# A change to a kernel

A Trainium2 kernel in raw Bass. Each change is traced through the code before it is run; then its result is given, and at the end why.

## The inputs

From the reference program:

~~~python
D_MODEL = 1024
BATCH = 1
SEQ = 512
DEPTH = 1
CHUNK = 64
D_MIX = D_MODEL
D_SSM = D_MIX // 2
D_ATT = D_MIX - D_SSM
SSM_GROUP = 16
N_SSM_GROUPS = D_SSM // SSM_GROUP
SSM_STATE = 64
HEAD_DIM = 64
N_HEADS = D_ATT // HEAD_DIM
LEFT_CHUNKS = 8
BAND = (LEFT_CHUNKS + 1) * CHUNK
MAX_REL = 128
D_FF = -(-8 * D_MODEL // (3 * 256)) * 256
D_IN = D_SSM + 3 * D_ATT
EPS = 1e-6
DT_MIN = 1e-3
DT_MAX = 1e-1
DEPTH_2 = 4
N_MIXERS = 3
SB_HEAD_DIM = 128
SB_HEADS = D_MODEL // SB_HEAD_DIM
DIFF_HALF_DIM = 128
DIFF_HEADS = D_MODEL // (2 * DIFF_HALF_DIM)
MEM_HEAD_DIM = 64
MEM_HEADS = 4
MEM_LEN = 256
MEM_WIDTH = MEM_HEADS * MEM_HEAD_DIM
MIX_WIDTH = D_MODEL
IN_WIDTH = 3 * MIX_WIDTH + MEM_WIDTH
OUT_IN_WIDTH = MIX_WIDTH + MEM_WIDTH
CONV_WIDTH = 3
D_FF_2 = -(-8 * D_MODEL // (3 * 256)) * 256
BLOCK_Q = 128
N_DIFF = (DEPTH_2 + 1) // 3
N_CONV = DEPTH_2 // 3
NORM_EPS = 1e-6
HEAD_NORM_EPS = 1e-5
LAMBDA_STD = 0.1
_drawn_inputs = setup_inputs
def setup_inputs(seed=0):
    out = dict(first_inputs(seed))
    for name, value in second_inputs(seed + 1).items():
        if name != "x":
            out[name + "_2"] = value
    return out
def setup_inputs(seed=0):
    import zlib
    import numpy as np
    out = dict(_drawn_inputs(seed))
    spreads = {}
    factors = {'ssm_lam_re': 8.0,
     'ssm_b_glu': 6.737,
     'lam_k1_2': 8.0,
     'g_diff_head_2': 4.678,
     'g_mem_2': 8.0,
     'g_final_2': 2.741}
    for name, (base, spread) in spreads.items():
        noise = np.random.default_rng([zlib.crc32(name.encode()), seed]).standard_normal(out[name].shape)
        drawn = base * np.exp(spread * noise) if base else spread * noise
        out[name] = __import__('jax').numpy.asarray(drawn.astype(out[name].dtype))
    for name, factor in factors.items():
        out[name] = (out[name] * factor).astype(out[name].dtype)
    return out
~~~

## The kernel

This version passes the check below. Parts that the changes do not touch are left out, as marked.

~~~python
import math
from contextlib import ExitStack
import concourse.bass as bass
from concourse import mybir
F32 = mybir.dt.float32
F32R = mybir.dt.float32r
ALU = mybir.AluOpType
ACT = mybir.ActivationFunctionType
AX = mybir.AxisListType
P = 128
T = 512
TT = T // P
D = 1024
KD = D // P
# ... lines 15 to 17 left out
GRP, HG, NS = 32, 16, 64
ST = GRP * NS // P
NH1, DH1 = 8, 64
MAXREL = 128
NL = 4
# ... lines 23 to 27 left out
UNIT = 2048
# ... lines 29 to 35 left out
L_V, L_O, L_GU, L_DN = 9, 13, 21, 43
# ... lines 37 to 65 left out
def at_slot(table, s, after=0):
# ... lines 67 to 85 left out
def build(nc, A, out, ext_dram):
    with ExitStack() as ctx:
        sems = {}
        def S(name):
            if name not in sems:
                sems[name] = ctx.enter_context(nc.semaphore(name))
            return sems[name]
        top = [1152]
        def at(name, offset, shape, dt=F32):
            return nc.alloc_sbuf_tensor_at(name, shape, dt, offset=offset)
# ... lines 96 to 101 left out
        hh = at("hh", H0, [P, KD, T], F32R)
        hl = at("hl", H0 + KD * T * 4, [P, KD, T], F32R)
# ... lines 104 to 107 left out
        whi = at("whi", WH0, [P, 2, UNIT], F32R)
        wh8 = at("wh8", WH0, [P, 8, BANK], F32R)
        WL0 = place(2 * UNIT * 4)
        wlo = at("wlo", WL0, [P, 2, UNIT], F32R)
# ... lines 112 to 137 left out
        rstdc = at("rstdc", place(TT * 4), [P, TT])
# ... lines 139 to 151 left out
        skew = nc.dram_tensor("bias_skew", (NH1, P, 640), F32, kind="Internal").ap()
# ... lines 153 to 186 left out
        QKV2 = A0 + 10 * 2 * T * 4
# ... lines 188 to 206 left out
        def bank(b, w=BANK, off=0):
            return ps[:, b * BANK + off:b * BANK + off + w]
# ... lines 209 to 214 left out
        STREAMED = 10
# ... lines 216 to 244 left out
        w_in2 = [A["w_in_2"][l].rearrange("(k p) n -> p k n", p=P) for l in range(NL)]
# ... lines 246 to 250 left out
        hi_made, lo_made, unit_used = S("hi_made"), S("lo_made"), S("unit_used")
        acc_free = S("acc_free")
# ... lines 253 to 266 left out
        def evictions(l):
            return L_O if l == 2 else 2 + 2 * (L_O - 2)
        def g_in(l):
            return G_L0 + sum(evictions(m) + 22 for m in range(l))
        def g_gu(l):
# ... lines 272 to 279 stand in the diff
                n -= max(0, min(u - u1 - 2, 20))
            return n
        def u_layer(l):
            return U_L0 + PER_LAYER * l
# ... lines 284 to 303 left out
        bsb = [rstd, sqacc]
        hacc = at("hacc", GS0, [P, T])
        hrst = at("hrst", GS0 + 2048, [P, T])
        yg = at("yg", H0 + 24576, [P, 4, T])
        gh = at("gh", A0, [P, 4, T], F32R)
        gl = at("gl", A0 + 8192, [P, 4, T], F32R)
        sig = at("sig", H0 + 16384, [P, 4, T])
# ... lines 311 to 316 stand in the diff
        WIDE = ZK[3]
        sticks_hi = at("sticks_hi", TMP + 10272, [P, WIDE], F32R)
        sticks_lo = at("sticks_lo", US0, [P, WIDE], F32R)
        sticks_t = at("sticks_t", TMP + 10272 + 4 * WIDE, [P, ZW - WIDE])
# ... lines 321 to 344 left out
        def _(sp):
            x_rows = A["x"][0].rearrange("(t p) d -> p t d", p=P)
            sp.dma_start(xtok[:, :, 0:256], x_rows[:, :, 0:256]).then_inc(S("x_part0"), 16)
            def load(slot, kn, cn, src, need):
                dst = raw[:, slot, 0:kn * cn].rearrange("p (k n) -> p k n", n=cn)
                if need is not None:
                    sp.wait_ge(lo_made, need)
                sp.dma_start(dst, src).then_inc(loaded[slot], 16)
            def pair_loop(n, u0, kn, cn, src_of, peel=0, per=2):
                def turn(i):
                    where, need = [], []
                    for j in range(per):
                        w, k0, kk, c0, step = src_of(j)
                        where.append((w, k0, kk, c0 + step * i if isinstance(i, int) else sp.snap(i * step + c0)))
                        u = u0 + j
                        if isinstance(i, int):
                            v = u + per * i - 1
                            need.append(v if v > 0 else None)
                        else:
                            need.append(sp.snap(i * per + (u - 1)))
                    for j in range(per):
                        w, k0, kk, off = where[j]
                        load((u0 + j) % 2, kk, cn, w[:, k0:k0 + kk, bass.ds(off, cn)], need[j])
                loop(sp, n, turn, peel)
# ... lines 369 to 373 left out
            for half in range(2):
                dst = raw[:, 0, UNIT // 2 * half:UNIT // 2 * half + UNIT // 2].rearrange("p (k n) -> p k n", n=256)
                sp.dma_start(dst, w_in1[:, 4 * half:4 * half + 4, 0:256]).then_inc(loaded[0] if half else S("half_loaded"), 16)
# ... lines 377 to 422 left out
            def bias(h):
                if h >= 2:
                    sp.wait_ge(S("a1_s"), 4 * (h - 1))
                else:
                    sp.wait_ge(acc_free, 6)
                    sp.wait_ge(S("const_r"), 2)
                near = bass.AP(tensor=skew.tensor, offset=640 * P * h + 127, ap=[[639, P], [1, 448]])
                last = bass.AP(tensor=skew.tensor, offset=640 * P * h + 639 * 64 + 575, ap=[[639, 64], [1, 64]])
                sp.dma_start(bsb[h % 2][:, 0:448], near).then_inc(S(f"bias{h % 2}"), 16)
                sp.dma_start(bsb[h % 2][64:128, 448:512], last).then_inc(S(f"bias{h % 2}"), 16)
            def out1_unit(j):
                k0, c0 = 4 * (1 - j // 2), 512 * (j in (0, 3))
                load((U_OUT1 + j) % 2, 4, 512, w_out1[:, k0:k0 + 4, c0:c0 + 512], U_OUT1 + j - 1)
            bias(0)
            bias(1)
            load(U_GLU % 2, 4, 512, w_glu[:, 0:4, :], U_GLU - 1)
# ... lines 439 to 447 left out
            for l in range(NL):
                for j in range(2):
                    u = U_KV + 2 * l + j
                    load(u % 2, KD, 256, w_kv2[l][:, :, 256 * j:256 * j + 256], u - 1)
# ... lines 452 to 458 stand in the diff
            def store(t, d):
                sp.dma_start(out_rows[:, t:t + 2, 512 * d:512 * d + 512], otok[:, t:t + 2, 512 * d:512 * d + 512]).then_inc(S("stored"), 16)
            sp.wait_ge(S("out_first"), 1)
# ... lines 462 to 472 left out
        def _(pool):
# ... lines 474 to 493 left out
            def link(ins):
                chain[0] += 1
                ins.then_inc(S("pool_chain"), 1)
# ... lines 497 to 580 left out
            for n in range(4):
# ... lines 582 to 586 left out
                if n == 1:
                    for r in range(2):
                        pool.wait_ge(unit_used, 7)
                        g.memset(st[r][:, :, :, 0:1], 0.0).then_inc(S("pool_set"), 1)
                    pool.wait_ge(acc_free, 6)
# ... lines 592 to 600 left out
        def _(act):
            a = nc.scalar
            def high(slot, load_need, used_need, n=UNIT):
                act.wait_ge(loaded[slot], load_need)
                if used_need is not None:
                    act.wait_ge(unit_used, used_need)
                a.activation(whi[:, slot, 0:n], raw[:, slot, 0:n], ACT.Copy).then_inc(hi_made, 1)
            def ahead(u0, i=0, per=0, j=0):
                v = u0 + j + 2
                if isinstance(i, int):
                    v += per * i
                    if v < UNITS:
                        high(v % 2, 16 * (v // 2 + 1), v - 1, width(v))
                else:
                    high(v % 2, i * (8 * per) + 16 * (v // 2 + 1), i * per + (v - 1))
# ... lines 616 to 627 left out
            def norm(r, b=6):
                act.wait_ge(ssum_done, r)
                sums_of = bank(b + 1, TT)
                if b == 6 and r > 2:
# ... lines 632 to 634 left out
                    act.wait_ge(S("sq_total"), TT * ((r - 1) // 2))
                    sums_of = sq_total[:, :]
                a.activation(sd[:, :], sums_of, ACT.Sqrt, bias=epsc[:, :], scale=1.0 / D).then_inc(sd_ready, 1)
# ... lines 638 to 646 left out
            def act_high(s, u0, d):
                if d == 4:
                    act.wait_ge(unit_used, u0 + 22)
# ... lines 650 to 654 left out
            def high_half(u, half, sem):
                w = slice(UNIT // 2 * half, UNIT // 2 * half + UNIT // 2)
                act.wait_ge(loaded[u % 2], 16 * (u // 2 + 1))
                act.wait_ge(unit_used, u - 1)
                a.activation(whi[:, u % 2, w], raw[:, u % 2, w], ACT.Copy).then_inc(sem, 1)
# ... lines 660 to 669 left out
            def seven(s, u0, gc, i, j):
                p, first = u0 % 2, isinstance(i, int) and i == 0 and j == 0
                last = isinstance(i, int) and i == STREAMED - 1 and j == 1
# ... lines 673 to 780 left out
            def first_high(f):
                act.wait_ge(S("x_tr"), f + 1)
                a.activation(hh[:, f, :], bank((4, 5, 6, 7, 2, 3, 4, 5)[f]), ACT.Identity, scale=col(C_MIX1 + f)).then_inc(h_hi, 1)
            first_high(0)
            act.wait_ge(S("half_loaded"), 16)
            a.activation(whi[:, 0, 0:UNIT // 2], raw[:, 0, 0:UNIT // 2], ACT.Copy).then_inc(S("half_hi"), 1)
# ... lines 787 to 789 left out
            a.activation(whi[:, 0, UNIT // 2:UNIT], raw[:, 0, UNIT // 2:UNIT], ACT.Copy).then_inc(hi_made, 1)
# ... lines 791 to 804 left out
            a.activation(sd[:, :], sums[:, 0, :], ACT.Sqrt, bias=epsc[:, :], scale=1.0 / D).then_inc(sd_ready, 1)
# ... lines 806 to 820 left out
            for u in range(7):
# ... lines 822 to 830 left out
                if u == 4:
                    act.wait_ge(S("rows_tr"), 4)
                    a.activation(ut[:, :, :].rearrange("p i c -> p (i c)"), bank(4, 4 * BANK), ACT.Copy).then_inc(S("ut_ready"), 1)
                    for half in range(2):
                        if half:
                            ahead(5)
                        act.wait_ge(S("bl_tr"), half + 1)
# ... lines 838 to 854 left out
            def tap_rows(half):
                act.wait_ge(S("k_added"), half + 1)
                taps = bank(4, 2 * BANK).rearrange("p (i n) -> p i n", i=8)
                for q in range(4):
                    rows = slice(32 * (3 - q), 32 * (3 - q) + 32)
                    a.activation(tm[rows, 8 * half:8 * half + 8, 32 * q:P], taps[rows, :, 0:P - 32 * q], ACT.Copy).then_inc(S("t_rows"), 1)
# ... lines 861 to 874 left out
            act.wait_ge(unit_used, 8)
# ... lines 876 to 934 left out
            for c in range(4):
                if c < 3:
                    act.wait_ge(S("glu_done"), c + 1)
                else:
                    act.wait_ge(unit_used, U_GLU + 1)
# ... lines 940 to 956 left out
            def memory_norm():
                act.wait_ge(S("mem_loaded"), 16)
                for t in range(2):
                    a.activation(gs[:, :, :].rearrange("p a n -> p (a n)"), mtok[:, t, :], ACT.Square,
                                 accum_out=sums[:, 0, t:t + 1]).then_inc(S("token_sq"), 1)
                    act.wait_ge(S("token_sq"), TT + t + 1)
                a.activation(rec[:, 0, 0:2], sums[:, 0, 0:2], ACT.Sqrt, bias=epsc[:, :], scale=1.0 / D).then_inc(S("mem_sd"), 1)
            swiglu(0, U_GU1, G_GU1, 1, memory_norm)
            def kv_out(n):
                act.wait_ge(unit_used, U_KV + n + 1)
# ... lines 967 to 1009 left out
                for h in at_slot(MPV, s, 1):
                    if h % 2:
                        memory_high(l, h // 2)
# ... lines 1013 to 1019 stand in the diff
                        a.activation(qk_hi[:, m, :], b[h // 2 % 2][:, h % 2, :], ACT.Copy).then_inc(S("qk_hi"), 1)
# ... lines 1021 to 1027 stand in the diff
                for h in at_slot(KZ, s):
                    act.wait_ge(S("k_z"), NH2 * idx + h + 1)
                    a.activation(rest[:, 0:ZW], ps[:, 0:ZW], ACT.Sigmoid, scale=-1.0).then_inc(S("k_sigmoid"), 1)
                    a.activation(stick[:, :], ps[:, 0:ZW], ACT.Sigmoid).then_inc(S("k_sigmoid"), 1)
                for h in at_slot(KPV, s, 1):
                    act.wait_ge(S("k_o"), NH2 * idx + h + 1)
                    a.activation(act2[:, h, 0, :], bank(3), ACT.Copy).then_inc(mix_hi, 1)
                for h in at_slot(KTURN, s):
                    n = NH2 * idx + h
# ... lines 1037 to 1070 left out
            def slot_step(l, s):
                memory_slot(l, s)
                if l == 1:
                    differential_slot(s)
                else:
                    stick_slot(l // 3, s)
# ... lines 1077 to 1081 left out
            for l in range(NL):
                u0 = u_layer(l)
                norm(3 + 2 * l)
                ahead(u0)
                if l == 2:
                    for n in range(L_O):
                        if n:
                            ahead(u0 + n)
                        memory_step(n)
                        conv_step(n)
                    conv_step(L_O)
                    for j in range(2):
                        ahead(u0 + L_O + j)
                else:
# ... lines 1096 to 1103 stand in the diff
                        slot_step(l, 4 * L_O + 2 * j)
                        slot_step(l, 4 * L_O + 2 * j + 1)
                for p in range(4):
                    for j in (range(2, 3), range(3, 4), range(4, 7), range(7, 8))[p]:
                        ahead(u0 + L_O + j)
# ... lines 1109 to 1111 left out
            sums_of = ps[:, 0:4 * BANK].rearrange("p (t n) -> p t n", t=TT)[:, :, 0:1]
            a.activation(sd[:, :].rearrange("p (t n) -> p t n", n=1), sums_of, ACT.Sqrt, bias=epsc[:, :], scale=1.0 / D).then_inc(sd_ready, 1)
            act.wait_ge(rstd_ready, 34)
            act.wait_ge(S("out_half"), 4)
            a.activation(otok[:, 1, 0:512], otok[:, 1, 0:512], ACT.Copy, scale=rstdc[:, 1:2]).then_inc(S("out_second"), 1)
            act.wait_ge(S("out_turned"), 1)
            for t in range(3):
                a.activation(otok[:, t, 512:1024], bank(4 + t), ACT.Copy, scale=rstdc[:, t:t + 1]).then_inc(S("out_second"), 1)
        @block.vector
        def _(dve):
            v = nc.vector
            chain = [0]
            def link(ins):
                chain[0] += 1
                ins.then_inc(S("vec_chain"), 1)
                dve.wait_ge(S("vec_chain"), chain[0])
            def low(u, i=0, per=0):
                if isinstance(i, int):
                    u += per * i
                    if u >= UNITS:
                        return
                    dve.wait_ge(hi_made, plain_units(u) + 1)
                else:
                    dve.wait_ge(hi_made, i * per + (u + 1))
                n = width(u) if isinstance(i, int) else UNIT
                v.tensor_tensor(wlo[:, u % 2, 0:n], raw[:, u % 2, 0:n], whi[:, u % 2, 0:n].bitcast(F32),
                                ALU.subtract).then_inc(lo_made, 1)
# ... lines 1139 to 1141 left out
            def residual(r, wait, src, mode, before={}, after={}, flush=(), amid={}):
# ... lines 1143 to 1157 left out
                for t in range(KD):
# ... lines 1159 to 1161 left out
                    if mode == "add":
                        ins = v.tensor_tensor(x[:, t, :], x[:, t, :], src(t), ALU.add)
                    else:
                        ins = v.scalar_tensor_tensor(out=x[:, t, :], in0=x[:, t, :], scalar=col(C_FIN1 + t),
                                                     in1=rstd[:, :], op0=ALU.mult, op1=ALU.mult)
                    ins.then_inc(x_new, 1)
# ... lines 1168 to 1182 left out
            def norm(r, b=6, after_diag=None, row=True):
                dve.wait_ge(sd_ready, r + 1)
                v.reciprocal(rstdc[:, :], sd[:, :]).then_inc(rstd_ready, 1)
# ... lines 1186 to 1240 left out
            def finish(s, i, g):
                src = banks_of[:, two_banks(ABANK[g], BBANK[g]), :]
                if g:
                    dve.wait_ge(silu_done, at_turn(i, 1, 11 * s + 1))
                    v.tensor_tensor(tiles_of_pair(i), src, gs[:, :, :], ALU.mult).then_inc(acc_free, 1)
                else:
                    v.tensor_tensor(gs[:, :, :], src, rs2[:, :, :], ALU.mult).then_inc(acc_free, 1)
            def seven(s, u0, gc, i, j):
                p, first = u0 % 2, isinstance(i, int) and i == 0 and j == 0
                last = isinstance(i, int) and i == STREAMED - 1 and j == 1
# ... lines 1251 to 1274 left out
                if not first:
                    dve.wait_ge(unit_used, at_turn(i, 2, u0 + 2 + j))
# ... lines 1277 to 1289 left out
            def low_half(u, half, sem):
                w = slice(UNIT // 2 * half, UNIT // 2 * half + UNIT // 2)
                v.tensor_tensor(wlo[:, u % 2, w], raw[:, u % 2, w], whi[:, u % 2, w].bitcast(F32), ALU.subtract).then_inc(sem, 1)
# ... lines 1293 to 1304 left out
            def swiglu(s, u0, gc, r):
# ... lines 1306 to 1325 left out
                dve.wait_ge(unit_used, u0 + 1)
                v.tensor_tensor(gs[:, :, :], ps[:, 4 * BANK:6 * BANK].rearrange("p (a n) -> p a n", a=2),
                                bc(rstd[:, :], 2), ALU.mult).then_inc(acc_free, 1)
# ... lines 1329 to 1334 left out
                dve.wait_ge(unit_used, u0 + 2)
                dve.wait_ge(silu_done, 11 * s + 1)
                v.tensor_tensor(actr[:, 0:2, :], ps[:, 6 * BANK:8 * BANK].rearrange("p (a n) -> p a n", a=2),
                                gs[:, :, :], ALU.mult).then_inc(acc_free, 1)
# ... lines 1339 to 1385 left out
            for gi in range(2):
                ins = v.tensor_copy(rows_s[0:ST, 2, NS * gi:NS * gi + NS], ldt[0:ST, gi:gi + 1].broadcast_to([ST, NS]))
# ... lines 1388 to 1663 left out
            def out1_ready(t):
                if t % 4 == 3:
                    dve.wait_ge(unit_used, U_OUT1 + 3 + t // 4)
# ... lines 1667 to 1724 left out
            def stick_slot(idx, m0, s):
                if s == KZ[0]:
                    link(v.memset(rest[:, ZW:ZW + 8], 1.0))
                for h in at_slot(KQK, s):
                    for m, b in enumerate((qp, kp)):
                        dve.wait_ge(S("qk_hi"), 2 * (NH2 * idx + h) + m + 1)
# ... lines 1731 to 1751 left out
                for h in at_slot(KTURN, s):
                    dve.wait_ge(S("k_at"), 2 * (NH2 * idx + h) + 2)
                    v.tensor_tensor(sticks_lo[:, :], ps[:, 0:WIDE], sticks_hi[:, :].bitcast(F32), ALU.subtract).then_inc(S("k_al"), 1)
                for h in at_slot(KPV, s, -2):
                    if h % 2 == 0:
                        dve.wait_ge(S("v_hi"), NH2 // 2 * idx + h // 2 + 1)
                        v.tensor_tensor(v_lo[:, :, :], vp[h // 2 % 2][:, 0:2, :], v_hi[:, :, :].bitcast(F32), ALU.subtract).then_inc(S("v_lo"), 1)
# ... lines 1759 to 1827 left out
            def conv_step(n):
# ... lines 1829 to 1831 left out
                if n in (3, 6, 9, 12):
                    dve.wait_ge(acc_free, g_in(2) + n + 1)
# ... lines 1834 to 1848 left out
            def out_pair(g, dst, scale=1.0):
                src = ps[:, 2 * BANK * (g % 2):2 * BANK * (g % 2) + 2 * BANK].rearrange("p (a n) -> p a n", a=2)
                v.scalar_tensor_tensor(out=dst, in0=src, scalar=scale, in1=bc(rstd[:, :], 2),
                                       op0=ALU.mult, op1=ALU.mult).then_inc(acc_free, 1)
            for l in range(NL):
                u0 = u_layer(l)
                norm(3 + 2 * l, after_diag=lambda: low(u0 + 2))
                dve.wait_ge(rstd_ready, 3 * (4 + 2 * l))
                m0 = 8 + 10 * l
                dve.wait_ge(unit_used, u0 + 1)
                out_pair(0, mq[:, :, :])
                if l == 2:
                    for n in range(1, L_O):
                        dve.wait_ge(unit_used, u0 + n + 1)
                        p, stream = divmod(n - 1, 3)
                        out_pair(n % 2, (q2, k2, vf)[stream][:, 2 * p:2 * p + 2, :])
                        low(u0 + n + 2)
                        memory_step(n)
                        conv_step(n)
                    conv_step(L_O)
                    lows(u0 + L_O + 2, u0 + L_O + 4)
                else:
# ... lines 1871 to 1882 stand in the diff
                            ins = v.scalar_tensor_tensor(out=(qp, kp)[stream][p % 2][:, half, :], in0=bank(4 + half),
                                                         scalar=1.0 if stream else DH2 ** -0.5, in1=rstd[:, :],
                                                         op0=ALU.mult, op1=ALU.mult)
                        ins.then_inc(acc_free, 1)
                    for n in range(2, L_O):
                        if n > 2:
# ... lines 1889 to 1898 stand in the diff
                            attention_slot(l, 4 * n + q)
                            if scores_first and q == 1:
                                low(u0 + n + 1)
                    out_half(L_O - 1, 1)
                    for j in range(2):
                        low(u0 + L_O + 1 + j)
                        attention_slot(l, 4 * L_O + 2 * j)
                        attention_slot(l, 4 * L_O + 2 * j + 1)
                    if l == 1:
                        attention_slot(l, 4 * L_O + 4)
                    low(u0 + L_O + 3)
                    for s in range(4 * L_O + (5 if l == 1 else 4), 4 * L_O + 7):
                        attention_slot(l, s)
                r = 4 + 2 * l
                def out_ready(t):
                    if t % 2:
                        dve.wait_ge(unit_used, u0 + L_O + 4 * (t // 4) + (t // 2) % 2 + 3)
# ... lines 1916 to 1933 left out
            v.reciprocal(rstdc[:, :], sd[:, :]).then_inc(rstd_ready, 1)
            dve.wait_ge(rstd_ready, 34)
            dve.wait_ge(S("out_half"), 4)
            for t in (0, 2, 3):
                v.tensor_scalar(otok[:, t, 0:512], otok[:, t, 0:512], rstdc[:, t:t + 1], None, ALU.mult).then_inc(S("out_first"), 1)
            dve.wait_ge(S("out_turned"), 1)
            v.tensor_scalar(otok[:, 3, 512:1024], bank(7), rstdc[:, 3:4], None, ALU.mult).then_inc(S("out_last"), 1)
        @block.tensor
        def _(pe):
            mm, tr = nc.tensor.matmul, nc.tensor.transpose
# ... lines 1944 to 1947 left out
            def unit_ready(u, i=0, per=0):
                pe.wait_ge(lo_made, u + 1 + per * i if isinstance(i, int) else i * per + (u + 1))
# ... lines 1950 to 1960 left out
            def token_tiles(slot, par, th, tl, n=TT, step=256):
                for t in range(n):
                    dst = ps[:, 2 * BANK * par + step * t:2 * BANK * par + step * t + 256]
                    for k in range(KD):
                        hs, ls = th[:, k, P * t:P * t + P], tl[:, k, P * t:P * t + P]
# ... lines 1966 to 1981 left out
            def norm_row(r, b=6):
                pe.wait_ge(rstd_ready, 3 * r + 2)
                if r:
                    pe.wait_ge(S("const_r"), 2)
                    mm(bank(b), negones[:, :], diag_hi[:, :], start=True, stop=False)
                    mm(bank(b), negones[:, :], diag_lo[:, :], start=False, stop=True).then_inc(S("rstd_row"), 1)
                else:
                    mm(bank(b), ones[:, :], sqacc[:, :], start=True, stop=True).then_inc(S("rstd_row"), 1)
            def first_turn(r, u0, b, nb):
# ... lines 1991 to 1993 left out
                feature_tiles(u0 % 2, lambda c: bank(b + c), XH, XL, gate=gate)[1].then_inc(unit_used, 1)
# ... lines 1995 to 2000 left out
                e.then_inc(unit_used, 1)
# ... lines 2002 to 2012 left out
            def inputs_to_states(n):
                for r in range(2):
                    for j in range(4):
                        i = 4 * n + j
                        e = mm(bank((6 if n else 4) + r, NC, NC * j), bl[:, i, r, :], ut[:, i, :], start=True, stop=True,
                               skip_group_check=True)
# ... lines 2019 to 2031 left out
            def between(u, c):
# ... lines 2033 to 2046 left out
                if (u, c) == (3, 1):
                    pe.wait_ge(acc_free, 2)
# ... lines 2049 to 2099 left out
            e.then_inc(unit_used, 1)
            for u in range(1, 8):
# ... lines 2102 to 2104 left out
                else:
                    pe.wait_ge(acc_free, u - 1)
                for c in range(2):
# ... lines 2108 to 2111 left out
                    else:
                        if (u, c) == (6, 1):
                            pe.wait_ge(acc_free, 6)
                        for t in (2 * c, 2 * c + 1):
                            for k in range(4):
                                f = 4 * (u - 6) + k
                                hs, ls = hh[:, f, P * t:P * t + P], hl[:, f, P * t:P * t + P]
# ... lines 2119 to 2124 left out
                    if c:
                        e.then_inc(unit_used, 1)
                    between(u, c)
            pe.wait_ge(S("in_taken"), 2)
            def outputs(n):
# ... lines 2130 to 2134 left out
                for j in range(4):
                    i, dst = 4 * n + j, bank(6, P, P * j)
                    mm(dst, ut[:, i, :], tm[:, i, :], start=True, stop=False, skip_group_check=True)
                    for r in range(2):
                        e = mm(dst, st[r][:, n % 2, j, :], cl[:, i, r, 1:5, :, :].rearrange("p s g h -> p (s g h)"), start=False, stop=r == 1,
                               skip_group_check=True)
# ... lines 2141 to 2218 left out
            def half_ssum(n):
                pe.wait_ge(S("hn_sum"), 4 * (n + 1))
                mm(bank(4 * n), ones[:, :], hacc[:, :], start=True, stop=True).then_inc(S("hn_ssum"), 1)
            unit_ready(U_GLU)
            for k in range(4):
                pe.wait_ge(S("gelu_lo"), k + 1)
                for c in range(4):
# ... lines 2226 to 2231 left out
                    if k == 3:
                        e.then_inc(S("glu_done") if c < 3 else unit_used, 1)
# ... lines 2234 to 2239 left out
            for p in range(4):
# ... lines 2241 to 2253 left out
                ends[3].then_inc(unit_used, 1)
# ... lines 2255 to 2272 left out
            def seven(s, u0, gc, i, j):
# ... lines 2274 to 2281 left out
                pe.wait_ge(acc_free, at_turn(i, 2, gc + 1 + j))
# ... lines 2283 to 2306 left out
            def last_corner(s, u0, i, j):
# ... lines 2308 to 2311 left out
                product("A22", u0 % 2, lambda k: (th[3][:, k, :], tl[3][:, k, :]), BBANK[1 - j], odd=1 - j).then_inc(unit_used, 1)
            def swiglu(s, u0, gc, r):
# ... lines 2314 to 2321 left out
                def down(i):
                    for j in range(6):
                        d = 6 * i + j
                        slot = (u0 + 22 + j) % 2
                        if d == 0:
                            pe.wait_ge(acc_free, gc + 21)
# ... lines 2328 to 2331 left out
                        if d == 6:
                            pe.wait_ge(acc_free, gc + 22)
# ... lines 2334 to 2346 left out
                        ends[3].then_inc(unit_used, 1)
# ... lines 2348 to 2359 left out
            def kv(n):
# ... lines 2361 to 2368 left out
                else:
                    for t in range(2):
                        for k in range(KD):
                            hs, ls = mh[:, k, P * t:P * t + P], ml[:, k, P * t:P * t + P]
# ... lines 2373 to 2378 left out
                e.then_inc(unit_used, 1)
# ... lines 2380 to 2413 left out
            def memory_slot(l, s):
                for h in at_slot(MPV, s):
                    if h == 0:
                        pe.wait_ge(acc_free, g_in(l) + 2)
                    memory_values(l, h)
                for h in at_slot(MZ, s):
                    if h:
                        pe.wait_ge(S("m_exp"), 4 * (MH * l + h))
                    else:
                        pe.wait_ge(acc_free, g_in(l) + 1)
# ... lines 2424 to 2428 left out
            def stick_slot(l, s):
                base, m0 = NH2 * (l // 3), 8 + 10 * l
                for h in at_slot(KPV, s):
                    pe.wait_ge(S("k_at"), 2 * (base + h + 1))
                    pe.wait_ge(S("k_al"), base + h + 1)
# ... lines 2434 to 2440 stand in the diff
                            three(dst, v_hi[:, j, c], v_lo[:, j, c], sticks_hi[:, keys], sticks_lo[:, keys], j == 0, False)
                            continue
                        e = mm(dst, vp[h // 2 % 2][:, j, c], sticks_t[:, ZK[j] - WIDE:ZK[j] - WIDE + wk(j)],
                               start=False, stop=j == 3, skip_group_check=True)
# ... lines 2445 to 2451 left out
                    e.then_inc(S("k_tr"), 1)
                for h in at_slot(KZ, s):
                    if h:
                        pe.wait_ge(S("k_at"), 2 * (base + h))
# ... lines 2456 to 2462 stand in the diff
                        dst, rows = ps[:, ZQ[i]:ZQ[i] + wq(i)], slice(P * i, P * i + P)
                        if i > 0:
                            e = three(dst, qk_hi[:, 0, rows], qk_lo[:, 0, rows], qk_hi[:, 1, 0:wq(i)], qk_lo[:, 1, 0:wq(i)], i != 2, True)
                            continue
                        e = mm(dst, q[:, h % 2, rows], k[:, h % 2, 0:wq(i)], start=True, stop=True, skip_group_check=True)
                    e.then_inc(S("k_z"), 1)
            def differential_slot(m0, s):
                g0 = g_in(1)
                if s == DZ[0] - 1:
                    pe.wait_ge(S("d_lam"), 2)
                    pe.wait_ge(mix_ready, m0 + 1)
                    mm(bank(3, 2), ones[:, :], lam[:, 0:2], start=True, stop=True).then_inc(S("d_lamsum"), 1)
                for hd in at_slot(DZ, s, 7):
# ... lines 2476 to 2478 left out
                    else:
                        pe.wait_ge(S("d_lamexp"), 1)
                    mm(bank(3), ones[:, :], osq[0][:, :], start=True, stop=True).then_inc(S("d_ssum"), 1)
                for hd in at_slot(DZ, s, 6):
# ... lines 2483 to 2489 stand in the diff
                                   dpt[:, ZK[j]:ZK[j] + wk(j)], start=j == 0, stop=j == 3, skip_group_check=True)
                    e.then_inc(S("d_pv"), 1)
                for hd in at_slot(DZ, s, 5):
                    pe.wait_ge(S("d_p"), 8 * (hd + 1))
# ... lines 2494 to 2498 left out
                for c in range(2):
                    for hd in at_slot(DZ, s, c):
                        m = 2 * hd + c
                        if c:
                            pe.wait_ge(S("d_s"), 4 * m)
                        elif hd:
# ... lines 2505 to 2511 stand in the diff
                        e.then_inc(S("d_z"), 1)
            def slot_step(l, s):
                memory_slot(l, s)
                if l == 1:
                    differential_slot(8 + 10 * l, s)
                else:
                    stick_slot(l, s)
            def quarter(slot, stream, q):
                half = q // 2
                if stream == 2:
                    dst = bank(4 + half, 256, 256 * (q % 2))
                    for k in range(KD):
                        hs, ls = hh[:, k, P * q:P * q + P], hl[:, k, P * q:P * q + P]
                        w = slice(256 * k, 256 * k + 256)
                        mm(dst, hs, whi[:, slot, w], start=k == 0, stop=False, skip_group_check=True)
                        mm(dst, ls, whi[:, slot, w], start=False, stop=False, skip_group_check=True)
                        e = mm(dst, hs, wlo[:, slot, w], start=False, stop=k == KD - 1, skip_group_check=True)
                    return e
                for k in range(4 * (q % 2), 4 * (q % 2) + 4):
# ... lines 2531 to 2536 stand in the diff
                if l == 0:
                    pe.wait_ge(S("kv_taken"), 2 * NL)
                for n in range(2, L_O):
                    unit_ready(u0 + n)
                    if l == 2:
                        pe.wait_ge(acc_free, g0 + n - 1)
# ... lines 2543 to 2553 stand in the diff
                def out_tiles(half, j, ks):
                    u = u0 + L_O + 4 * half + j
                    unit_ready(u)
                    for k in ks:
                        if half == 0 and k >= 5 and k < 8:
                            pe.wait_ge(mix_ready, mix_index(l, k) + 1)
                        for c in range(2):
                            w = slice(256 * (k % 5) + P * c, 256 * (k % 5) + P * c + P)
                            e = three(bank(out_bank(l, 4 * half + 2 * (j % 2) + c)), whi[:, u % 2, w], wlo[:, u % 2, w], AH(k), AL(k),
# ... lines 2563 to 2566 left out
                for j in range(2):
                    u = u0 + L_O + j
                    for c in range(2):
                        if l != 2:
                            slot_step(l, 4 * L_O + 2 * j + c)
                        if j == 0:
                            pe.wait_ge(acc_free, g0 + evictions(l) - 1 + c)
# ... lines 2574 to 2578 left out
                    e.then_inc(unit_used, 1)
# ... lines 2580 to 2583 left out
                out_tiles(0, 2, (6, 7)).then_inc(unit_used, 1)
                out_tiles(0, 3, (5, 6, 7)).then_inc(unit_used, 1)
                for j in range(2):
                    out_tiles(1, j, range(5)).then_inc(unit_used, 1)
                for j in (2, 3):
                    out_tiles(1, j, (8, 9, 5, 6, 7)).then_inc(unit_used, 1)
# ... lines 2590 to 2630 left out
~~~

## The check

Each version is built for the chip and then run in the instruction-level simulator with its race detector on. The run must end, and the outputs must be finite and agree with the reference within bounds. A version can fail by a data race, a semaphore race, a deadlock, NaN or inf, wrong values, a read of memory that it has not written, or a refusal by the build. The simulator fills memory that was never written with NaN and refuses most reads of bytes that still belong to an earlier tile.

## Change 1, to the kernel above

~~~diff
--- before.py
+++ after.py
@@ -272,8 +272,14 @@
             return g_in(l) + evictions(l)
         def evicted(n, half):
             return n + 1 if n < 2 else 2 + 2 * (n - 2) + half + 1
-        def sub_index(l, n):
-            return (L_O - 2) * (0, 1, 2, 2)[l] + n - 1
+        def sub_index(l, n, half=0):
+            return (L_O - 1) * (0, 1, 2, 2)[l] + n - (n < 3 or (n, half) == (3, 0))
+        def unit_of(p, stream):
+            return 1 + 3 * p + stream if p >= 2 else (1 + 4 * p + stream if stream < 2 else 3)
+        def values_taken(p, last):
+            return evicted(unit_of(p, 2) + (p < 2 and last), 1 if p < 2 else last)
+        def role(n):
+            return ((0, 0), (0, 1), (0, 2), (1, 2), (1, 0), (1, 1))[n - 1] if n <= 6 else divmod(n - 1, 3)
         def plain_units(u):
             n = u
             for u1 in [U_GU1] + [U_L0 + PER_LAYER * l + L_GU for l in range(NL)]:
@@ -311,6 +317,7 @@
         qp = [at(f"qp{i}", QKV2 + 12288 * i, [P, 2, T]) for i in range(2)]
         kp = [at(f"kp{i}", QKV2 + 12288 * i + 4096, [P, 2, T]) for i in range(2)]
         vp = [at(f"vp{i}", QKV2 + 12288 * i + 8192, [P, TT, 256]) for i in range(2)]
+        v01 = at("v01", QKV2 + 8192, [P, 2, 3072])
         TMP = QKV2 + 24576
         rest = at("rest", TMP, [P, ZW + 8])
         stick = at("stick", TMP + 5152, [P, ZW])
@@ -452,7 +459,16 @@
             for l in range(NL):
                 u0 = u_layer(l)
                 load(u0 % 2, KD, 256, w_in2[l][:, :, 3 * D:3 * D + 256], u0 - 1)
-                pair_loop(2, u0 + 1, KD, 256, lambda j: (w_in2[l], 0, KD, D * (j % 3) + 256 * (j // 3), 512), per=6)
+                if l == 2:
+                    pair_loop(2, u0 + 1, KD, 256, lambda j: (w_in2[l], 0, KD, D * (j % 3) + 256 * (j // 3), 512), per=6)
+                else:
+                    for n in range(1, L_O):
+                        p, stream = role(n)
+                        if n in (3, 4):
+                            load((u0 + n) % 2, 4, 512, w_in2[l][:, 4 * p:4 * p + 4, 2 * D:2 * D + 512], u0 + n - 1)
+                        else:
+                            c0 = D * stream + 256 * p
+                            load((u0 + n) % 2, KD, 256, w_in2[l][:, :, c0:c0 + 256], u0 + n - 1)
                 pair_loop(2, u0 + L_O, 5, 256, lambda j: (w_o2[l], 5 * (j // 2), 5, 256 * (j % 2), 512), per=4)
                 swiglu(u0 + L_GU, w_f2[l], 0, w_f2[l], FF, w_d2[l])
             out_rows = out[:, :].rearrange("(t p) d -> p t d", p=P)
@@ -1013,7 +1029,7 @@
             def stick_slot(idx, s):
                 for h in at_slot(KQK, s):
                     n, l = NH2 * idx + h, 3 * idx
-                    act.wait_ge(acc_free, g_in(l) + evicted(2 + 3 * (h // 2), h % 2))
+                    act.wait_ge(acc_free, g_in(l) + evicted(unit_of(h // 2, 1), h % 2))
                     if n:
                         act.wait_ge(S("k_z"), n)
                     for m, b in enumerate((qp, kp)):
@@ -1021,7 +1037,7 @@
                 for h in at_slot(KPV, s, -2):
                     if h % 2 == 0:
                         n = NH2 * idx + h
-                        act.wait_ge(acc_free, g_in(3 * idx) + evicted(3 + 3 * (h // 2), 0))
+                        act.wait_ge(acc_free, g_in(3 * idx) + values_taken(h // 2, 0))
                         if n:
                             act.wait_ge(S("k_o"), n)
                         a.activation(v_hi[:, :, :], vp[h // 2 % 2][:, 0:2, :], ACT.Copy).then_inc(S("v_hi"), 1)
@@ -1096,8 +1112,9 @@
                     for n in range(2, L_O):
                         if l != 1 and 4 * n == KZ[0]:
                             a.preload_act_table_set("sigmoid_and_others")
-                        ahead(u0 + n - 1)
                         for q in range(4):
+                            if q == (2 if n == 4 else 0):
+                                ahead(u0 + n - 1)
                             slot_step(l, 4 * n + q)
                     for j in range(3):
                         ahead(u0 + L_O - 1 + j)
@@ -1871,12 +1888,16 @@
                     dve.wait_ge(unit_used, u0 + 2)
                     out_pair(1, qp[0][:, :, :], DH2 ** -0.5)
                     def out_half(n, half):
-                        if half:
+                        if half and n != 3:
                             dve.wait_ge(unit_used, u0 + n + 1)
                         else:
-                            dve.wait_ge(S("sub_used"), sub_index(l, n))
-                        p, stream = divmod(n - 1, 3)
-                        if stream == 2:
+                            dve.wait_ge(S("sub_used"), sub_index(l, n, half))
+                        p, stream = role(n)
+                        if n in (3, 4):
+                            t = 2 * p + half
+                            ins = v.tensor_scalar(v01[:, :, 256 * t:256 * t + 256], bank(4 + half).rearrange("p (a n) -> p a n", a=2),
+                                                  rstdc[:, t:t + 1], None, ALU.mult)
+                        elif stream == 2:
                             ins = v.tensor_tensor(vp[p % 2][:, 2 * half:2 * half + 2, :], bank(4 + half).rearrange("p (t n) -> p t n", t=2),
                                                   bcl(rstdc[:, 2 * half:2 * half + 2], 256), ALU.mult)
                         else:
@@ -1889,10 +1910,12 @@
                             out_half(n - 1, 1)
                         memory_slot(l, 4 * n)
                         scores_first = l == 1 and 4 * n in DZ
-                        if not scores_first:
+                        if not scores_first and n != 4:
                             low(u0 + n + 1)
                         for q in range(4):
-                            if q == 2:
+                            if n == 4 and q == 2:
+                                low(u0 + n + 1)
+                            if q == (3 if n in (3, 4) else 2):
                                 out_half(n, 0)
                             if q:
                                 memory_slot(l, 4 * n + q)
@@ -2434,7 +2457,7 @@
                     pe.wait_ge(S("v_lo"), (base + h) // 2 + 1)
                     if h:
                         pe.wait_ge(mix_ready, m0 + 2 + h)
-                    pe.wait_ge(acc_free, g_in(l) + evicted(3 + 3 * (h // 2), 1))
+                    pe.wait_ge(acc_free, g_in(l) + values_taken(h // 2, 1))
                     for j in range(4):
                         dst, keys, c = bank(3, T - P * j, P * j), slice(ZK[j], ZK[j] + wk(j)), slice(P * (h % 2), P * (h % 2) + P)
                         if j < 2:
@@ -2456,7 +2479,7 @@
                         pe.wait_ge(S("k_al"), base + h)
                     else:
                         pe.wait_ge(mix_ready, m0 + 2)
-                    pe.wait_ge(acc_free, g_in(l) + evicted(2 + 3 * (h // 2), h % 2))
+                    pe.wait_ge(acc_free, g_in(l) + evicted(unit_of(h // 2, 1), h % 2))
                     q, k = qp[h // 2 % 2], kp[h // 2 % 2]
                     pe.wait_ge(S("qk_lo"), 2 * (base + h + 1))
                     for i in (0, 2, 3, 1):
@@ -2483,7 +2506,7 @@
                     pe.wait_ge(S("d_pt"), hd + 1)
                     if hd:
                         pe.wait_ge(S("d_on"), 2 * hd)
-                    pe.wait_ge(acc_free, g0 + evicted(3 + 3 * hd, 1))
+                    pe.wait_ge(acc_free, g0 + values_taken(hd, 1))
                     for d in range(2):
                         for j in range(4):
                             e = mm(bank(6 + d, T - P * j, P * j), vp[hd % 2][:, j, P * d:P * d + P],
@@ -2505,7 +2528,7 @@
                             pe.wait_ge(S("d_pt"), hd)
                         else:
                             pe.wait_ge(mix_ready, m0 + 2)
-                        pe.wait_ge(acc_free, g0 + evicted(2 + 3 * hd, c))
+                        pe.wait_ge(acc_free, g0 + evicted(unit_of(hd, 1), c))
                         for i in (0, 2, 3, 1):
                             e = mm(ps[:, ZQ[i]:ZQ[i] + wq(i)], qp[hd % 2][:, c, P * i:P * i + P], kp[hd % 2][:, c, 0:wq(i)],
                                    start=i != 2, stop=True, skip_group_check=True)
@@ -2531,6 +2554,14 @@
                     w = slice(256 * k + P * half, 256 * k + P * half + P)
                     e = three(bank(4 + half), whi[:, slot, w], wlo[:, slot, w], hh[:, k, :], hl[:, k, :], k == 0, k == KD - 1)
                 return e
+            def value_rows(u0, t, half):
+                for k in range(4 * half, 4 * half + 4):
+                    hs, ls = hh[:, k, P * t:P * t + P], hl[:, k, P * t:P * t + P]
+                    slot, w = (u0 + 3 + half) % 2, slice(512 * (k % 4), 512 * (k % 4) + 512)
+                    mm(bank(4 + t % 2), hs, whi[:, slot, w], start=k == 0, stop=False, skip_group_check=True)
+                    mm(bank(4 + t % 2), ls, whi[:, slot, w], start=False, stop=False, skip_group_check=True)
+                    e = mm(bank(4 + t % 2), hs, wlo[:, slot, w], start=False, stop=k == KD - 1, skip_group_check=True)
+                return e
             for l in range(NL):
                 u0, g0, m0, r = u_layer(l), g_in(l), 8 + 10 * l, 3 + 2 * l
                 first_turn(r, u0, 0, 6)
@@ -2543,11 +2574,24 @@
                         feature_tiles((u0 + n) % 2, lambda c: bank(2 * (n % 2) + c), XH, XL)[1].then_inc(unit_used, 1)
                         memory_step(n)
                         continue
+                    if n in (3, 4):
+                        for q in range(4):
+                            slot_step(l, 4 * n + q)
+                            if q < 2:
+                                pe.wait_ge(acc_free, g0 + evicted(n - 1, q))
+                            elif (n, q) == (3, 2):
+                                unit_ready(u0 + 4)
+                            e = value_rows(u0, 2 * (n - 3) + q % 2, q // 2)
+                            if n == 4 and q % 2:
+                                e.then_inc(unit_used, 1)
+                            elif q >= 2:
+                                e.then_inc(S("sub_used"), 1)
+                        continue
                     for q in range(4):
                         slot_step(l, 4 * n + q)
                         if n > 2 and q % 2 == 0:
                             pe.wait_ge(acc_free, g0 + evicted(n - 1, q // 2))
-                        e = quarter((u0 + n) % 2, (n - 1) % 3, q)
+                        e = quarter((u0 + n) % 2, role(n)[1], q)
                         if q == 1:
                             e.then_inc(S("sub_used"), 1)
                     e.then_inc(unit_used, 1)
~~~

### Trace

1. Diff, in order.
- `sub_index` gets a `half`; `unit_of`, `values_taken` and `role` are new.
- `v01` aliases `vp[0]` and `vp[1]`.
- SP: layers 0, 1 and 3 load units in `role` order, and units 3 and 4 become 4 x 512 blocks.
- ACT: waits use the new maps; `ahead` moves to q == 2 at n == 4.
- DVE: `out_half` evicts n = 3, 4 through `v01`; `low` moves at n == 4; the first eviction moves to q == 3 for n = 3, 4.
- PE: waits are remapped; `value_rows` and its branch are added, on banks 4 and 5, `sub_used`, `unit_used`.

2. Are the maps consistent? `role(1..6)` gives (0,0),(0,1),(0,2),(1,2),(1,0),(1,1); from 7 on, `divmod` gives (2,0) up to (3,2) at 12. `unit_of(0,0)`=1, `(0,1)`=2, `(1,0)`=5, `(1,1)`=6, `(2,0)`=7, `(3,2)`=12. Both agree. `values_taken(p<2, 0)` is `evicted(3,1)`=6 and `(p<2, 1)` is `evicted(4,1)`=8, which cover row tiles 0,1 and then all four.

3. Addresses of `v01`. It starts at QKV2+8192, which is `vp[0]`. Its second row starts 3072*4 = 12288 bytes later, at QKV2+20480, which is `vp[1]`. The largest column touched is 1023, so the last byte touched is below QKV2+24576 = `TMP`. The slice `v01[:, a, 256*t:...]` equals `vp[a][:, t, :]`. Every row tile 0..3 is written for both pairs before `evicted(4,1)`.

4. Weights. Unit 3 loads row blocks k 0..3 and unit 4 loads 4..7, columns 2D..2D+511, 2048 values each. `value_rows` picks slot `(u0+3+half)%2` and column `512*(k%4)`. The source matches. Columns 0..255 are pair 0 and the rest pair 1, as `(a n)` with a=2 splits them.

5. PSUM groups. n=3: q0 starts tile 0 in bank 4, q1 starts tile 1 in bank 5, q2 finishes bank 4, q3 finishes bank 5. `start=k == 0` occurs only with half 0, so there is one start per bank and nothing clears the partial sum unless a slot step uses banks 4 or 5. The old quarters also left sums open there across slot steps. The output is 512 fp32, one bank. n=4 repeats this for tiles 2 and 3.

6. Bank reuse. PE at n=3 waits `evicted(2,0)`, `evicted(2,1)` at q0, q1; at n=4 `evicted(3,0)`, `evicted(3,1)`; n=5 waits `evicted(4,0)` at q0 and `evicted(4,1)` at q2. The DVE increments `acc_free` in that same order. Each bank has its reader's completion before the next start.

7. `sub_used` counts in one layer: n=2 gives 1, n=3 gives 2 and 3, n=4 gives 4, n=5 gives 5, ... n=12 gives 12 = L_O-1. `sub_index`: (2)=1, (3,0)=2, (3,1)=3, 4=4, 12=12; the bases 0, 12, 24 match layers 0, 1, 3. Exact.

8. `unit_used`: n=2 ends at u0+3, n=4 q1 gives u0+4 (unit 3 finished, half 0 of tile 3), and n=4 q3 gives u0+5. `out_half(4,1)` waits u0+5, which fits.

9. Could PE hang at n=3 q2 on `unit_ready(u0+4)`? ACT `ahead(u0+2)` at n=3 q0 makes unit u0+4, waiting for `unit_used` u0+3, reached after n=2. DVE `low(u0+4)` is issued before attention slot 12. SP waits `lo_made` u0+3. No cycle.

10. Unit 5 overwrites unit 3's slot. ACT at n=4 q2 waits `unit_used` u0+4, produced by PE at q1 after slot 17; ACT has passed slots 16 and 17. DVE `low(u0+5)` comes at q2, and `out_half(4,0)` at q3 waits for PE q2. PE reaches q2 without it, slot 18 following DVE's `low`. n=5 then resumes: unit 6 waits `unit_used` u0+5.

11. Is `low(u0+5)` ever run twice? For l == 1 with 16 in `DZ`, `scores_first` is true at n=4, and the kept line `if scores_first and q == 1` would call it, then q==2 again, pushing `lo_made` one ahead. `DZ` is in left-out lines. The printed lines do not settle it, so this stays a possible fault and not a found one.

12. Key pair 1 now arrives with unit 6 instead of 5. Its half 0 is evicted just before slot 26, half 1 before slot 28. Any `KQK`/`KZ` entry for head 2 earlier than 26, or `DZ[1]` earlier than that, would make PE or ACT wait on a product that PE issues later. Likewise the first values need slot 20 on PE, against 16 before. Those tables are left out too. The remapped waits ask for the right counts, so a mismatch would give a hang, not stale data.

13. Do early writes to `vp[1]` hit a live buffer? It was written with unit 6; it is now written from slot 15. Previous-layer readers lie behind the `unit_used` wait that precedes `out_pair(0, ...)`. Whether memory scratch aliases those bytes is in left-out lines; no printed buffer does.

14. Later reuse: `vp[0]` for pair 2 is still written at unit 9 and `vp[1]` for pair 3 at unit 12, same places as before. `qp`, `kp` from n=7 on are unchanged.

15. Operand legality: `tensor_scalar` reads one PSUM tensor and a [P,1] SBUF scalar `rstdc[:, t:t+1]`, writing fp32 SBUF. The Trainium skill's vector engine page allows a [P,1] operand read per partition, and its PSUM page allows one PSUM tensor input. The value belongs to row tile t, which is what token rows need.

16. Weighing: every printed count closes exactly. The riskiest new access is the write of unit 5 over unit 3's `whi` slot, closed by the `unit_used` increment at n==4, q==1. The open risks are the hidden slot tables (a hang, or a doubled `low`). The forecast is a pass, with moderate confidence.

Verdict before the run: it passes the check (chance of passing: 62 in 100).

### Result

The version read memory that it had not written, or went out of bounds.

~~~text
RuntimeError: Attempt to read data for sbuf tensor vp0_171 (id: 128) accessed memory that's potentially conflicting with
  - v01_173 (line 95, 
~~~

## Trying a fix

The message names a read through `vp0_171` of bytes tied to `v01_173`; its line 95 belongs to `v01` and lies in `at`, and the text is cut after it. The change allocated `v01` at QKV2+8192, the start of `vp[0]`, and `out_half` writes units 3 and 4 only through it. Later `v_hi` and the value products read through `vp`, so the addresses match but the tensor does not. Second pair: 8192+12288 = 20480, `vp[1]`, the same slip. `v01` spans 24576 bytes, also across `qp[1]`, `kp[1]` and past `TMP`. The values must be written through the tensor that is read. Views of `v01` would keep the overlap with `qp[1]` and `kp[1]`, so two writes per row tile into `vp[0]` and `vp[1]` are preferred, both finished before the single `acc_free` increment.

~~~diff
--- before.py
+++ after.py
@@ -318,5 +318,4 @@
         kp = [at(f"kp{i}", QKV2 + 12288 * i + 4096, [P, 2, T]) for i in range(2)]
         vp = [at(f"vp{i}", QKV2 + 12288 * i + 8192, [P, TT, 256]) for i in range(2)]
-        v01 = at("v01", QKV2 + 8192, [P, 2, 3072])
         TMP = QKV2 + 24576
         rest = at("rest", TMP, [P, ZW + 8])
@@ -1896,6 +1895,9 @@
                         if n in (3, 4):
                             t = 2 * p + half
-                            ins = v.tensor_scalar(v01[:, :, 256 * t:256 * t + 256], bank(4 + half).rearrange("p (a n) -> p a n", a=2),
-                                                  rstdc[:, t:t + 1], None, ALU.mult)
+                            for pair in range(2):
+                                ins = v.tensor_scalar(vp[pair][:, t, :], bank(4 + half, 256, 256 * pair),
+                                                      rstdc[:, t:t + 1], None, ALU.mult)
+                                if pair == 0:
+                                    link(ins)
                         elif stream == 2:
                             ins = v.tensor_tensor(vp[p % 2][:, 2 * half:2 * half + 2, :], bank(4 + half).rearrange("p (t n) -> p t n", t=2),
~~~

Writer and reader now name the same tensors, and `v01` is gone. `link` makes the first write finish before the second starts, so one `acc_free` increment still covers both and all its counts stay. The new `vec_chain` counts are kept by `chain`. The remaining risk is what the early stop hid: the left-out slot tables may give a hang in a score or value slot, or a doubled `low` in layer 1. That keeps the chance moderate. Chance of passing: 66 in 100.

The patched version passed the check.

The pass confirms that writing through `vp` removes the refusal, and that no hang or doubled `low` fails the check. The patch writes the same values to the same bytes and keeps the counts that the readers wait for, so it quiets the check and mends no fault that a chip would be expected to meet. It does not show that `link` is needed, since no run left it out; the patched version was not run on a chip. The patch gives up the single write of both pairs: each row tile now takes two, with a wait between them. Units 3 and 4 were the only printed use of `v01`.

## Why change 1 failed

The deciding rule is the check's: most reads are refused when their bytes still belong to another tensor, however well addresses and waits agree. Before the change each `vp` buffer was both written and read under its own name. By the code, `v_hi` already waits for `values_taken(h // 2, 0)`, count 6, after both row tiles are evicted. The products wait for `values_taken(h // 2, 1)`, count 8. By the printed code, only the checker objects to these reads through `vp`; a chip was not run.

The trace in hindsight. The addresses in step 3 are right, but the step stopped too early. It took "The slice `v01[:, a, 256*t:...]` equals `vp[a][:, t, :]`" for enough, and never asked under which name the bytes were written before `vp[0]` was read. The separate `at(...)` calls and the unchanged `vp[h // 2 % 2]` reads showed the answer. Step 13 asked about live buffers but missed this too. Step 16 then named the `whi` slot as the riskiest access.

Step 9 says `low(u0+4)` comes before slot 12. If `scores_first` holds at n=3, the kept line issues it after slot 13, still before `out_half(3, 0)`, so the no-cycle result stands.

The possible faults of steps 11 and 12 lie in lines that the patched version leaves unchanged. Its pass shows that neither fails the check. The other counts hold on recount: `values_taken` 6 and 8, and `sub_used` 1 to 12 per layer.

To carry over. When a change adds a second tensor over existing bytes so that one instruction can write several buffers, check that every later read uses the tensor that wrote them or a view of it. Matching addresses and waits do not satisfy this checker.
